# A change to a kernel

A Trainium2 kernel in Tile for eight cores. Each change is traced through the code before it is run; then its result is given, and at the end why.

## The reference

~~~python
import jax, jax.numpy as jnp
from jax import lax
import numpy as np
D_MODEL = 1024
BATCH = 1
SEQ = 1024
DEPTH = 1
N_HEADS = 8
HEAD_DIM = 64
ATTN_WIDTH = N_HEADS * HEAD_DIM
CONV_WIDTH = D_MODEL // 2
CONV_K = 3
FFN_CONV_K = 3
D_FF = 2816
Q_BLOCK = 128
N_MOD = 6
RMS_EPS = 1e-6
NEG_INF = -1e30
IN_SPLITS = [CONV_WIDTH, CONV_WIDTH, CONV_WIDTH,
             ATTN_WIDTH, ATTN_WIDTH, ATTN_WIDTH,
             N_HEADS,
             D_MODEL, D_MODEL]
IN_WIDTH = sum(IN_SPLITS)
IN_OFFSETS = list(np.cumsum(IN_SPLITS)[:-1])
kernel_name = "hybrid_shortconv_fox_convffn_adaln"
def rmsnorm(x, g):
    xf = x.astype(jnp.float32)
    inv = lax.rsqrt(jnp.mean(xf * xf, axis=-1, keepdims=True) + RMS_EPS)
    return (xf * inv).astype(x.dtype) * g
def causal_dwconv(u, w):
    K = w.shape[0]
    S = u.shape[1]
    up = jnp.pad(u, ((0, 0), (K - 1, 0), (0, 0)))
    out = up[:, 0:S, :] * w[0]
    for k in range(1, K):
        out = out + up[:, k:k + S, :] * w[k]
    return out
def forgetting_attention(q, k, v, log_f):
    B, S, H, hd = q.shape
    nb = S // Q_BLOCK
    scale = 1.0 / np.sqrt(hd)
    F = jnp.cumsum(log_f, axis=1)
    qb = q.reshape(B, nb, Q_BLOCK, H, hd).transpose(1, 0, 3, 2, 4)
    Fq = F.reshape(B, nb, Q_BLOCK, H).transpose(1, 0, 3, 2)
    kh = k.transpose(0, 2, 1, 3)
    vh = v.transpose(0, 2, 1, 3)
    Fk = F.transpose(0, 2, 1)
    kpos = jnp.arange(S)
    def one_block(args):
        i, qi, Fqi = args
        qpos = i * Q_BLOCK + jnp.arange(Q_BLOCK)
        s = jnp.einsum('bhqd,bhkd->bhqk', qi, kh).astype(jnp.float32) * scale
        s = s + (Fqi[..., None] - Fk[:, :, None, :])
        s = jnp.where(kpos[None, :] <= qpos[:, None], s, NEG_INF)
        p = jax.nn.softmax(s, axis=-1)
        return jnp.einsum('bhqk,bhkd->bhqd', p.astype(vh.dtype), vh)
    o = lax.map(one_block, (jnp.arange(nb), qb, Fq))
    return o.transpose(1, 0, 3, 2, 4).reshape(B, S, H * hd)
def setup_float32(seed: int = 0) -> dict:
    key = jax.random.key(0)
    ks = jax.random.split(key, 17)
    L = DEPTH
    def nrm(k, shape, s):
        return jax.random.normal(k, shape, jnp.float32) * s
    return {
        "x": nrm(ks[0], (BATCH, SEQ, D_MODEL), 1.0),
        "c": nrm(ks[1], (BATCH, D_MODEL), 1.0),
        "w_ada": nrm(ks[2], (L, D_MODEL, N_MOD * D_MODEL), 0.5 * D_MODEL ** -0.5),
        "b_ada": nrm(ks[3], (L, N_MOD * D_MODEL), 0.02),
        "norm1_g": 1.0 + nrm(ks[4], (L, D_MODEL), 0.02),
        "w_in": nrm(ks[5], (L, D_MODEL, IN_WIDTH), D_MODEL ** -0.5),
        "b_f": 3.0 + nrm(ks[6], (L, N_HEADS), 0.5),
        "conv_a_w": nrm(ks[7], (L, CONV_K, CONV_WIDTH), CONV_K ** -0.5),
        "q_norm_g": 1.0 + nrm(ks[8], (L, HEAD_DIM), 0.02),
        "k_norm_g": 1.0 + nrm(ks[9], (L, HEAD_DIM), 0.02),
        "w_branch_a": nrm(ks[10], (L, CONV_WIDTH, D_MODEL), CONV_WIDTH ** -0.5),
        "w_branch_b": nrm(ks[11], (L, ATTN_WIDTH, D_MODEL), ATTN_WIDTH ** -0.5),
        "w_out": nrm(ks[12], (L, D_MODEL, D_MODEL), D_MODEL ** -0.5),
        "norm2_g": 1.0 + nrm(ks[13], (L, D_MODEL), 0.02),
        "w_up": nrm(ks[14], (L, D_MODEL, 2 * D_FF), D_MODEL ** -0.5),
        "conv_ffn_w": nrm(ks[15], (L, FFN_CONV_K, 2 * D_FF), FFN_CONV_K ** -0.5),
        "w_down": nrm(ks[16], (L, D_FF, D_MODEL), D_FF ** -0.5),
    }
def reference_float32(x, c, w_ada, b_ada, norm1_g, w_in, b_f, conv_a_w, q_norm_g, k_norm_g,
              w_branch_a, w_branch_b, w_out, norm2_g, w_up, conv_ffn_w, w_down):
    B, S, _ = x.shape
    for l in range(DEPTH):
        mod = jnp.einsum('bd,de->be', jax.nn.silu(c), w_ada[l]) + b_ada[l]
        sh1, sc1, g1, sh2, sc2, g2 = jnp.split(mod, N_MOD, axis=-1)
        h = rmsnorm(x, norm1_g[l]) * (1.0 + sc1[:, None, :]) + sh1[:, None, :]
        proj = jnp.einsum('bsd,de->bse', h, w_in[l])
        cb, cc, cv, q, k, v, f_logit, ga, gb = jnp.split(proj, IN_OFFSETS, axis=-1)
        ya = cb * causal_dwconv(cc * cv, conv_a_w[l])
        q = rmsnorm(q.reshape(B, S, N_HEADS, HEAD_DIM), q_norm_g[l])
        k = rmsnorm(k.reshape(B, S, N_HEADS, HEAD_DIM), k_norm_g[l])
        v = v.reshape(B, S, N_HEADS, HEAD_DIM)
        log_f = jax.nn.log_sigmoid((f_logit + b_f[l]).astype(jnp.float32))
        yb = forgetting_attention(q, k, v, log_f)
        ya = jnp.einsum('bsc,cd->bsd', ya, w_branch_a[l])
        yb = jnp.einsum('bsc,cd->bsd', yb, w_branch_b[l])
        merged = jax.nn.sigmoid(ga) * ya + jax.nn.sigmoid(gb) * yb
        mix = jnp.einsum('bsd,de->bse', merged, w_out[l])
        x = x + g1[:, None, :] * mix
        h2 = rmsnorm(x, norm2_g[l]) * (1.0 + sc2[:, None, :]) + sh2[:, None, :]
        u = jnp.einsum('bsd,df->bsf', h2, w_up[l])
        u = causal_dwconv(u, conv_ffn_w[l])
        gate, val = jnp.split(u, 2, axis=-1)
        ff = jnp.einsum('bsf,fd->bsd', jax.nn.silu(gate) * val, w_down[l])
        x = x + g2[:, None, :] * ff
    return x
_drawn_inputs = setup_float32
def setup_float32(seed=0):
    import zlib
    import numpy as np
    out = dict(_drawn_inputs(seed))
    spreads = {}
    factors = {'norm1_g': 7.598,
     'b_f': 35.102,
     'q_norm_g': 64.0,
     'k_norm_g': 64.0,
     'norm2_g': 64.0,
     'w_branch_b': 3.641}
    for name, (base, spread) in spreads.items():
        noise = np.random.default_rng([zlib.crc32(name.encode()), seed]).standard_normal(out[name].shape)
        drawn = base * np.exp(spread * noise) if base else spread * noise
        out[name] = __import__('jax').numpy.asarray(drawn.astype(out[name].dtype))
    for name, factor in factors.items():
        out[name] = (out[name] * factor).astype(out[name].dtype)
    return out
def setup_inputs():
    return {k: jnp.asarray(v).astype(jnp.bfloat16) for k, v in setup_float32(0).items()}
def reference(**inputs):
    out = reference_float32(**{k: v.astype(jnp.float32) for k, v in inputs.items()})
    return jax.tree.map(lambda v: v.astype(jnp.bfloat16), out)
~~~

## The kernel

This version passes the check below.

~~~python
import concourse.bass as bass
import concourse.tile as tile
from concourse import mybir
from concourse.libnrt import CoreAddress
from concourse.replica_groups import get_dma_mask_from_physical, logical_to_physical_core_id
from contextlib import ExitStack
F32 = mybir.dt.float32
BF = mybir.dt.bfloat16
ALU = mybir.AluOpType
ACTF = mybir.ActivationFunctionType
AX = mybir.AxisListType
ET = mybir.EngineType
GROUPS = [list(range(8))]
EPS = 1e-6
LNEXP = "natural_log_exp_and_others"
SILU = "silu_and_others"
EXPTANH = "exp_and_others"
def input_shard_spec():
    w8 = ("core_a", "core_b", "hbm")
    return {
        "c": (None, w8),
        "w_ada": (None, w8, None),
    }
def kernel(tc, ins, outs):
    nc = tc.nc
    ve, sc, gp, pe, sp = nc.vector, nc.scalar, nc.gpsimd, nc.tensor, nc.sync
    x, out = ins["x"], outs[0]
    pid_sp = sp.partition_id()
    pid_v = ve.partition_id()
    pid_g = gp.partition_id()
    with ExitStack() as es:
        es.enter_context(nc.allow_low_precision(reason="bf16 operands"))
        es.enter_context(nc.allow_non_contiguous_dma(reason="small params"))
        wp = es.enter_context(tc.sbuf_pool(name="wp", bufs=1))
        wk = es.enter_context(tc.sbuf_pool(name="wk", bufs=2))
        pp = es.enter_context(tc.psum_pool(name="pp", bufs=1))
        es.enter_context(tc.manual_schedule(engines={ET.PE, ET.Activation, ET.DVE, ET.SP, ET.Pool}))
        def ps1(name):
            return pp.tile([128, 512], F32, name=name, tag="ps1", bufs=8)
        def psb(name):
            return pp.tile([128, 8, 128], BF, name=name, tag="ps1", bufs=8)
        def sb(shape, dt, name, tag=None):
            return wp.tile(shape, dt, name=name, tag=tag or name)
        xg = sb([128, 8, 8, 128], BF, "xg")
        mg0 = sb([128, 8, 16], F32, "mg0")
        mg1 = sb([128, 8, 32], F32, "mg1")
        yar = sb([128, 4, 130], BF, "yar")
        ybr = sb([128, 4, 130], BF, "ybr")
        gr = sb([128, 2, 8, 130], BF, "gr")
        first = es.enter_context(ExitStack())
        cc = first.enter_context(tc.collective(
            replica_groups=GROUPS, sems=11, shared_outs=[t[:] for t in (xg, mg0, mg1, yar, ybr, gr)]))
        nsem = iter(range(11))
        def send(dst, src, **pat):
            s = cc.sems[next(nsem)]
            inc = cc.remote_dma_broadcast_einops(dst, src, remote_sem=s, **pat)
            cc.wait_inc(s, inc, acquire=[dst])
        loaded = []
        def load(dst, src, free=False):
            if len(loaded) >= 3 and not free:
                gd = wk.tile([1, 2], BF, name="gd")
                sp.dma_start(out=gd[:], in_=loaded[-3])
            sp.dma_start(out=dst, in_=src)
            probe = dst
            while len(probe.shape) > 2:
                probe = probe[:, 0]
            loaded.append(probe[0:1, 0:2])
        def guard(src):
            gd = wk.tile([1, 2], src.dtype, name="gd0")
            sp.dma_start(out=gd[:, 0 : src.shape[1]], in_=src)
        c_sb = sb([128, 1], BF, "c_sb")
        sp.dma_start(out=c_sb[:], in_=ins["c"][0, :].rearrange("(p o) -> p o", o=1))
        wada0 = sb([128, 2048], BF, "wada0")
        sc.dma_start(out=wada0[:], in_=ins["w_ada"][0, :, 0:2048])
        sc.preload_act_table_set(LNEXP)
        xo = sb([128, 1024], BF, "xo", "kT")
        sp.dma_start(out=xo[:], in_=x[0, bass.ds(pid_sp * 128, 128), :])
        bfr = sb([128, 1], BF, "bfr")
        prmA = sb([56, 128], BF, "prmA")
        qkg = sb([128, 1], BF, "qkg")
        win = ins["w_in"][0].rearrange("(k p) e -> p k e", p=128)
        wq = sb([128, 8, 193], BF, "wq")
        def load_q(i, o):
            load(wq[:, :, 64 * i : 64 * i + 64], win[:, :, bass.ds(pid_sp * 64 + o, 64)])
        load_q(0, 1536)
        guard(wada0[0:1, 0:2])
        load_q(1, 2048)
        load_q(2, 2560)
        sp.dma_start(out=wq[:, :, 192:193], in_=win[:, :, bass.ds(pid_sp + 3072, 1)])
        hot = sb([128, 256], BF, "hot", "rb2")
        ve.memset(hot[:], 0.0)
        def warm(n):
            for _ in range(2 * n):
                p = ps1("warm")
                pe.matmul(p[:, 0:256], lhsT=hot[:, 0:128], rhs=hot[:], start=True, stop=True)
        warm(8)
        ident = sb([128, 128], BF, "ident")
        gp.memset(ident[:], 0.0)
        gp.affine_select(out=ident[:], in_=ident[:], compare_op=ALU.not_equal, fill=1.0, base=0,
                         pattern=[[-1, 128]], channel_multiplier=1)
        gp.dma_start(out=prmA[0:48, :], in_=ins["b_ada"][0].rearrange("(k p) -> k p", p=128))
        gp.dma_start(out=prmA[48:56, :], in_=ins["norm1_g"][0].rearrange("(k p) -> k p", p=128))
        gp.dma_start(out=qkg[0:64, :], in_=ins["q_norm_g"][0].rearrange("(p o) -> p o", o=1))
        gp.dma_start(out=qkg[64:128, :], in_=ins["k_norm_g"][0].rearrange("(p o) -> p o", o=1))
        gp.dma_start(out=bfr[:], in_=ins["b_f"][0:1, bass.ds(pid_g, 1)].to_broadcast([128, 1]))
        onesf = sb([128, 128], F32, "onesf")
        ve.memset(onesf[:], 1.0)
        meanb = sb([128, 128], BF, "meanb")
        ve.memset(meanb[:], 1.0 / 1024)
        blk = sb([128, 128], BF, "blk")
        ve.memset(blk[:], 0.0)
        ve.memset(blk[0:64, 0:64], 1.0 / 64)
        ve.memset(blk[64:128, 64:128], 1.0 / 64)
        epsc = sb([128, 1], F32, "epsc")
        ve.memset(epsc[:], EPS)
        vn = sb([128, 8, 65], BF, "vn")
        ve.memset(vn[:, :, 64:65], 1.0)
        f5 = sb([128, 8, 5], BF, "f5")
        ve.memset(f5[:, :, 0:2], 1.0)
        pre = sb([128, 9], F32, "pre")
        ve.memset(pre[:, 0:1], 0.0)
        cf = sb([128, 4], F32, "cf")
        ve.tensor_scalar(cf[:, 0:1], c_sb[:], -1.0, 80.0, ALU.mult, ALU.min)
        sc.activation(cf[:, 1:2], cf[:, 0:1], ACTF.Exp)
        ve.tensor_scalar(cf[:, 1:2], cf[:, 1:2], 1.0, None, ALU.add)
        ve.reciprocal(cf[:, 2:3], cf[:, 1:2])
        ve.tensor_tensor(cf[:, 3:4], cf[:, 2:3], c_sb[:], ALU.mult)
        chl = sb([128, 2], BF, "chl")
        ve.tensor_copy(chl[:, 0:1], cf[:, 3:4])
        ve.tensor_tensor(chl[:, 1:2], cf[:, 3:4], chl[:, 0:1], ALU.subtract)
        modT = sb([128, 48], F32, "modT")
        own0 = sb([128, 16], F32, "own0")
        own1 = sb([128, 32], F32, "own1")
        def mod_part(w, n, own):
            p = ps1("modp")
            for j in range(n):
                pe.matmul(p[:, 2 * j : 2 * j + 2], lhsT=w[:, 128 * j : 128 * j + 128], rhs=chl[:], start=True, stop=True)
            ve.tensor_reduce(out=own[:, 0:n], in_=p[:, 0 : 2 * n].rearrange("p (n t) -> p n t", t=2), axis=AX.X, op=ALU.add)
        mod_part(wada0, 16, own0)
        send(mg0[:], own0[:], repeat="R p f -> S p R f")
        xsq = sb([128, 1024], BF, "xsq", "qT")
        ssq = sb([128, 2], F32, "ssq")
        inv = sb([128, 2], F32, "inv")
        sc.activation(xsq[:, 0:512], xo[:, 0:512], ACTF.Square, accum_out=ssq[:, 0:1])
        ve.scalar_tensor_tensor(out=xsq[:, 512:1024], in0=xo[:, 512:1024], scalar=1.0, in1=xo[:, 512:1024],
                                op0=ALU.mult, op1=ALU.mult, accum_out=ssq[:, 1:2])
        warm(2)
        prmT = sb([128, 68], F32, "prmT")
        pt = psb("prmp")
        pe.transpose(pt[:, 0, 0:56], prmA[:], ident[0:56, 0:56])
        ve.tensor_tensor(inv[:, 0:1], ssq[:, 0:1], ssq[:, 1:2], ALU.add)
        ve.tensor_copy(prmT[:, 0:56], pt[:, 0, 0:56])
        sc.activation(inv[:, 1:2], inv[:, 0:1], ACTF.Ln, bias=epsc[:], scale=1.0 / 1024)
        sc.activation(inv[:, 1:2], inv[:, 1:2], ACTF.Exp, scale=-0.5)
        ve.tensor_reduce(out=modT[:, 0:16], in_=mg0[:].rearrange("p r n -> p n r"), axis=AX.X, op=ALU.add)
        ve.tensor_tensor(modT[:, 0:16], modT[:, 0:16], prmT[:, 0:16], ALU.add)
        a1 = sb([128, 8], F32, "a1")
        ve.scalar_tensor_tensor(out=a1[:], in0=modT[:, 8:16], scalar=1.0, in1=prmT[:, 48:56], op0=ALU.add, op1=ALU.mult)
        xn = sb([128, 1024], BF, "xn", "sqk")
        sc.activation(xn[:, 0:256], xo[:, 0:256], ACTF.Copy, scale=inv[:, 1:2])
        for c in (256, 640):
            ve.tensor_scalar(xn[:, c : c + 384], xo[:, c : c + 384], inv[:, 1:2], None, ALU.mult)
        wcr = sb([128, 8, 448], BF, "wcr")
        def load_g(k):
            load(wcr[:, k : k + 4, 192:448], win[:, k : k + 4, bass.ds(pid_sp * 256 + 3080, 256)], True)
        load_g(0)
        xh = sb([2, 1024], BF, "xh")
        sp.dma_start(out=xh[:], in_=x[0, bass.ds(((pid_sp + 7) % 8) * 128 + 126, 2), :])
        prmB = sb([55, 128], BF, "prmB")
        sp.dma_start(out=prmB[0:8, :], in_=ins["norm2_g"][0].rearrange("(k p) -> k p", p=128))
        for h in range(2):
            sp.dma_start(out=prmB[8:11, 64 * h : 64 * h + 64], in_=ins["conv_a_w"][0][:, bass.ds(pid_sp * 64, 64)])
        cfw = sb([44, 3, 128], BF, "cfw")
        ph = [psb(f"ph{k}") for k in range(8)]
        for k in range(8):
            pe.transpose(ph[k][:, 0, :], xn[:, 128 * k : 128 * k + 128], ident[:])
        h1 = sb([128, 8, 128], BF, "h1")
        for k in range(8):
            src = ph[k][:, 0, :]
            if k % 2:
                sc.activation(h1[:, k, :], src, ACTF.Identity, bias=modT[:, k : k + 1], scale=a1[:, k : k + 1])
            else:
                ve.tensor_scalar(h1[:, k, :], src, a1[:, k : k + 1], modT[:, k : k + 1], ALU.mult, ALU.add)
        for k0, k1 in ((0, 1), (1, 2), (2, 4), (4, 6), (6, 8)):
            send(xg[:, :, k0:k1, :], h1[:, k0:k1, :], repeat="R p k t -> S p R k t")
        identf = sb([128, 128], F32, "identf")
        ve.tensor_copy(identf[:], ident[:])
        qkgf = sb([128, 1], F32, "qkgf")
        ve.tensor_scalar(qkgf[0:64, :], qkg[0:64, :], 0.125, None, ALU.mult)
        ve.tensor_copy(qkgf[64:128, :], qkg[64:128, :])
        trif = sb([128, 128], F32, "trif")
        gp.affine_select(out=trif[:], in_=onesf[:], compare_op=ALU.is_ge, fill=0.0, base=0,
                         pattern=[[1, 128]], channel_multiplier=-1)
        bff = sb([128, 1], F32, "bff")
        ve.tensor_copy(bff[:], bfr[:])
        qT = sb([69, 1024], BF, "qT")
        kT = sb([69, 1024], BF, "kT")
        gp.memset(qT[64:69, :], 1.0)
        cmask = sb([128, 128], BF, "cmask")
        gp.memset(cmask[:], 0.0)
        gp.affine_select(out=cmask[:], in_=cmask[:], compare_op=ALU.is_ge, fill=-1e30, base=0,
                         pattern=[[-1, 128]], channel_multiplier=1)
        gp.memset(qT[64:66, :], 0.0)
        cmaskT = sb([128, 128], BF, "cmaskT")
        gp.memset(cmaskT[:], 0.0)
        gp.affine_select(out=cmaskT[:], in_=cmaskT[:], compare_op=ALU.is_ge, fill=-1e30, base=0,
                         pattern=[[1, 128]], channel_multiplier=-1)
        T = sb([128, 514], F32, "T")
        gp.memset(T[0:64, 0:2], 0.0)
        mall = sb([128, 8], F32, "mall")
        gp.memset(mall[:], 1.0)
        gp.memset(mall[:, 0:1], 0.0)
        m0 = sb([128, 1], F32, "m0")
        ve.tensor_copy(m0[:], mall[:, bass.ds(pid_v, 1)])
        yas = sb([64, 8, 130], BF, "yas")
        ybs = sb([64, 8, 130], BF, "ybs")
        gs = [sb([128, 8, 130], BF, f"gs{i}") for i in range(2)]
        for t in (yas, ybs, gs[0], gs[1]):
            gp.memset(t[:, 0, 0:2], 0.0)
        guard(h1[0:1, 7, 0:2])
        load_g(4)
        for i, o in enumerate((512, 1024, 0)):
            load(wcr[:, :, 64 * i : 64 * i + 64], win[:, :, bass.ds(pid_sp * 64 + o, 64)], True)
        sp.dma_start(out=cfw[:], in_=ins["conv_ffn_w"][0].rearrange("t (k p) -> k t p", p=128))
        wada1 = sb([128, 4096], BF, "wada1")
        for i in range(2):
            load(wada1[:, 2048 * i : 2048 * i + 2048], ins["w_ada"][0, :, 2048 + 2048 * i : 4096 + 2048 * i], True)
        wab = sb([128, 8, 1024], BF, "wab")
        for i, nme in enumerate(("w_branch_a", "w_branch_b")):
            for j in (0, 2):
                load(wab[:, 4 * i + j : 4 * i + j + 2, :],
                     ins[nme][0].rearrange("(q j) d -> q j d", j=4)[:, j : j + 2, :])
        wo = sb([128, 8, 1024], BF, "wo")
        wor = ins["w_out"][0].rearrange("(k p) d -> p k d", p=128)
        for k in range(0, 8, 2):
            load(wo[:, k : k + 2], wor[:, k : k + 2])
        wur = ins["w_up"][0].rearrange("(k p) (g f) -> p k g f", p=128, g=2)
        wdr = ins["w_down"][0].rearrange("(f p) d -> p f d", p=128)
        wu = [None] * 11
        wd = []
        def fill_up(w, i, gs=(0, 1)):
            for g in gs:
                load(w[:, :, g, :], wur[:, :, g, 256 * i : 256 * i + 256])
        def load_up(i, tag):
            wu[i] = sb([128, 8, 2, 256], BF, f"wu{i}", tag)
            fill_up(wu[i], i)
        def load_down(i, tag):
            w = sb([128, 22, 256], BF, f"wd{i}", tag)
            for f0, f1 in ((0, 11), (11, 22)):
                load(w[:, f0:f1, :], wdr[:, f0:f1, 256 * i : 256 * i + 256])
            wd.append(w)
        for i in range(2):
            load_up(i, None)
        wu[2] = sb([128, 8, 2, 256], BF, "wu2")
        fill_up(wu[2], 2)
        wu[3] = sb([128, 8, 2, 256], BF, "wu3")
        fill_up(wu[3], 3, (0,))
        xown = sb([128, 8, 130], BF, "xown")
        def residual():
            pt = psb("xtp")
            for k in range(8):
                pe.transpose(pt[:, k, :], xo[:, 128 * k : 128 * k + 128], ident[:])
            ve.tensor_copy(xown[:, :, 2:130], pt[:])
        def residual_halo():
            pt = psb("xhp")
            for k in range(8):
                pe.transpose(pt[:, k, 0:2], xh[:, 128 * k : 128 * k + 128], ident[0:2, 0:2])
            ve.tensor_copy(xown[:, :, 0:2], pt[:, :, 0:2])
        pqk = [ps1(f"pqk{h}") for h in range(2)]
        sqk = sb([128, 1024], BF, "sqk")
        rst = sb([128, 1024], F32, "rst")
        nfl = sb([128, 8], F32, "nfl")
        pvf = [ps1(f"pvf{h}") for h in range(2)]
        def qkvf(*ks):
            for h in range(2):
                for k in ks:
                    pe.matmul(pqk[h][:], lhsT=wq[:, k, 0:128], rhs=xg[:, 4 * h : 4 * h + 4, k, :],
                              start=k == 0, stop=k == 7)
            for b in range(8):
                for k in ks:
                    pe.matmul(pvf[b // 4][:, 65 * (b % 4) : 65 * (b % 4) + 65], lhsT=xg[:, b, k, :], rhs=wq[:, k, 128:193],
                              start=k == 0 and b % 4 == 0, stop=k == 7 and b % 4 == 3)
        def qk_norm(h):
            cs = slice(512 * h, 512 * h + 512)
            pv = ps1("pss")
            pe.matmul(pv[:], lhsT=blk[:], rhs=sqk[:, cs], start=True, stop=True)
            sc.activation(rst[:, cs], pv[:], ACTF.Ln, bias=epsc[:])
            sc.activation(rst[:, cs], rst[:, cs], ACTF.Exp, scale=-0.5)
        def qk_put(h):
            cs = slice(512 * h, 512 * h + 512)
            ve.scalar_tensor_tensor(out=qT[0:64, cs], in0=pqk[h][0:64, :], scalar=qkgf[0:64, :], in1=rst[0:64, cs],
                                    op0=ALU.mult, op1=ALU.mult)
            ve.scalar_tensor_tensor(out=kT[0:64, cs], in0=pqk[h][64:128, :], scalar=qkgf[64:128, :],
                                    in1=rst[64:128, cs], op0=ALU.mult, op1=ALU.mult)
        def vf_put(h):
            hb = slice(4 * h, 4 * h + 4)
            pr = pvf[h][:, 0:260].rearrange("p (b e) -> p b e", e=65)
            ve.tensor_scalar(nfl[:, hb], pr[:, :, 64], bff[:], -1.0, ALU.add, ALU.mult)
            ve.tensor_copy(vn[:, hb, 0:64], pr[:, :, 0:64])
        def proj(p, c0, n, h):
            for k in range(8):
                pe.matmul(p, lhsT=wcr[:, k, c0 : c0 + n], rhs=xg[:, 4 * h : 4 * h + 4, k, :], start=k == 0, stop=k == 7)
        cvn = sb([128, 512], F32, "cvn")
        y = sb([128, 512], F32, "y")
        def conv_in(h):
            p = ps1("cvp")
            proj(p[:], 0, 128, h)
            me, ot = (slice(0, 64), slice(64, 128)) if h == 0 else (slice(64, 128), slice(0, 64))
            sc.copy(cvn[me, :], p[ot, :])
            def fin():
                ve.tensor_tensor(T[me, 2:514], p[me, :], cvn[me, :], ALU.mult)
            return fin
        def gates(g, h, mid=None):
            p = ps1("gat")
            for k in range(8):
                if mid and k == 4:
                    mid()
                pe.matmul(p[:], lhsT=wcr[:, k, 192 + 128 * g : 320 + 128 * g], rhs=xg[:, 4 * h : 4 * h + 4, k, :],
                          start=k == 0, stop=k == 7)
            def fin():
                sc.copy(gs[g][:, 4 * h : 4 * h + 4, 2:130], p[:].rearrange("p (s f) -> p s f", f=128))
            return fin
        def gates_send(g):
            ve.tensor_copy(gs[g][:, 1:8, 0:2], gs[g][:, 0:7, 128:130])
            send(gr[:, g], gs[g][:], rearrange="R p S f -> S p R f")
        sg = sb([128, 2, 8, 130], F32, "sg")
        def tanh(g):
            sc.activation(sg[:, g], gr[:, g], ACTF.Tanh, scale=0.5)
        residual()
        warm(5)
        for ks in ((0,), (1,), (2, 3), (4, 5), (6, 7)):
            qkvf(*ks)
        for h in range(2):
            sc.activation(sqk[:, 512 * h : 512 * h + 512], pqk[h][:], ACTF.Square)
            vf_put(h)
        lf = sb([128, 8], F32, "lf")
        tf = sb([128, 8], F32, "tf")
        sc.activation(tf[:], nfl[:], ACTF.Abs)
        sc.activation(tf[:], tf[:], ACTF.Exp, scale=-1.0)
        sc.activation(tf[:], tf[:], ACTF.Ln, bias=1.0)
        ve.scalar_tensor_tensor(out=lf[:], in0=nfl[:], scalar=0.0, in1=tf[:], op0=ALU.max, op1=ALU.add)
        ve.tensor_tensor_scan(out=pre[:, 1:9], data0=onesf[:, 0:8], data1=lf[:], initial=0.0, op0=ALU.mult, op1=ALU.add)
        qk_norm(0)
        qk_norm(1)
        fr = sb([128, 8], F32, "fr")
        def cum():
            pc = ps1("cum")
            pe.matmul(pc[:, 0:8], lhsT=trif[:], rhs=lf[:], start=True, stop=False)
            pe.matmul(pc[:, 0:8], lhsT=onesf[:], rhs=pre[:, 0:8], start=False, stop=True)
            ve.tensor_copy(f5[:, :, 2], pc[:, 0:8])
            ve.tensor_tensor(fr[:], pc[:, 0:8], f5[:, :, 2], ALU.subtract)
            ve.tensor_copy(f5[:, :, 3], fr[:])
            ve.tensor_tensor(f5[:, :, 4], fr[:], f5[:, :, 3], ALU.subtract)
        nm = sb([128, 8], F32, "nm")
        nmh = sb([128, 8, 2], BF, "nmh")
        PT = sb([128, 12, 512], BF, "PT")
        nm2 = sb([128, 4, 2], F32, "nm2")
        def row_max(i):
            n = 128 * (i + 1)
            for c0 in range(0, n, 512):
                S = ps1("S")
                cn = min(512, n - c0)
                last = c0 + cn == n
                pe.matmul(S[:, 0:cn], lhsT=qT[:, 128 * i : 128 * i + 128], rhs=kT[:, c0 : c0 + cn],
                          start=True, stop=not last)
                if last:
                    pe.matmul(S[:, cn - 128 : cn], lhsT=ident[:], rhs=cmask[:], start=False, stop=True)
                dst = nm[:, i : i + 1] if n <= 512 else nm2[:, i - 4, c0 // 512 : c0 // 512 + 1]
                ve.tensor_reduce(out=dst, in_=S[:, 0:cn], axis=AX.X, op=ALU.max, negate=True)
        def split_max(h):
            hb = slice(4 * h, 4 * h + 4)
            if h:
                ve.tensor_tensor(nm[:, hb], nm2[:, :, 0], nm2[:, :, 1], ALU.min)
            ve.tensor_copy(nmh[:, hb, 0], nm[:, hb])
            ve.tensor_tensor(nmh[:, hb, 1], nm[:, hb], nmh[:, hb, 0], ALU.subtract)
        def put_max(h):
            p = ps1("nmp")
            for b4 in range(4):
                pe.matmul(p[64:66, 128 * b4 : 128 * b4 + 128], lhsT=nmh[:, 4 * h + b4, :], rhs=ident[:], start=True, stop=True)
            sc.copy(qT[64:66, 512 * h : 512 * h + 512], p[64:66, :])
        def attend(h, fill=()):
            fill = list(fill)
            nj = 4 * h + 4
            o = ps1("o")
            ov = o[:, 0:260].rearrange("p (b e) -> p b e", e=65)
            def av(j):
                for b in range(max(0, j - 4 * h), 4):
                    pe.matmul(ov[:, b, :], lhsT=PT[:, 4 * h + j, 128 * b : 128 * b + 128], rhs=vn[:, j, :],
                              start=j == 0 and b == 0, stop=j == nj - 1 and b == 3)
            for j in range(nj):
                q0 = max(0, 128 * j - 512 * h)
                s = ps1("sT")
                diag = 128 * j >= 512 * h
                pe.matmul(s[:, q0:512], lhsT=kT[:, 128 * j : 128 * j + 128], rhs=qT[:, 512 * h + q0 : 512 * h + 512],
                          start=True, stop=not diag)
                if diag:
                    pe.matmul(s[:, q0 : q0 + 128], lhsT=ident[:], rhs=cmaskT[:], start=False, stop=True)
                sc.activation(PT[:, 4 * h + j, q0:512], s[:, q0:512], ACTF.Exp)
                if fill:
                    fill.pop(0)()
                if j > 1:
                    av(j - 2)
            for f in fill:
                f()
            av(nj - 2)
            av(nj - 1)
            rl = sb([128, 4], F32, f"rl{h}")
            on = sb([128, 4, 64], BF, f"on{h}")
            def norm():
                ve.reciprocal(rl[:], ov[:, :, 64])
                ve.tensor_tensor(on[:], ov[:, :, 0:64], rl[:].unsqueeze(2).to_broadcast([128, 4, 64]), ALU.mult)
            def put():
                pt = psb("onp")
                for b in range(4):
                    pe.transpose(pt[0:64, b, :], on[:, b, :], ident[:])
                ve.tensor_copy(ybs[:, 4 * h : 4 * h + 4, 2:130], pt[0:64, 0:4, :])
                if h == 0:
                    ve.tensor_copy(ybs[:, 1:5, 0:2], ybs[:, 0:4, 128:130])
                else:
                    ve.tensor_copy(ybs[:, 5:8, 0:2], ybs[:, 4:7, 128:130])
            return norm, put
        g00 = gates(0, 0, cum)
        qk_put(0)
        def forget():
            pf = [ps1(f"fT{h}") for h in range(2)]
            for b in range(8):
                pe.matmul(pf[b // 4][64:69, 128 * (b % 4) : 128 * (b % 4) + 128], lhsT=f5[:, b, :], rhs=ident[:], start=True, stop=True)
            sc.copy(kT[64:69, 0:512], pf[0][64:69, :])
            sc.copy(kT[64:69, 512:1024], pf[1][64:69, :])
        g00()
        qk_put(1)
        g01 = gates(0, 1, forget)
        g01()
        sc.preload_act_table_set(EXPTANH)
        for i in range(4):
            row_max(i)
        split_max(0)
        gates_send(0)
        c0 = conv_in(0)
        mod_part(wada1, 32, own1)
        send(mg1[:], own1[:], repeat="R p f -> S p R f")
        put_max(0)
        row_max(4)
        row_max(5)
        a0 = attend(0, [lambda: None, lambda: row_max(6), lambda: row_max(7)])
        tanh(0)
        split_max(1)
        c1 = conv_in(1)
        prmp = psb("prmp2")
        pe.transpose(prmp[:, 0, 0:11], prmB[0:11, :], ident[0:11, 0:11])
        ve.tensor_copy(prmT[:, 56:67], prmp[:, 0, 0:11])
        put_max(1)
        ve.tensor_reduce(out=modT[:, 16:48], in_=mg1[:].rearrange("p r n -> p n r"), axis=AX.X, op=ALU.add)
        ve.tensor_tensor(modT[:, 16:48], modT[:, 16:48], prmT[:, 16:48], ALU.add)
        a2 = sb([128, 8], F32, "a2")
        ve.scalar_tensor_tensor(out=a2[:], in0=modT[:, 32:40], scalar=1.0, in1=prmT[:, 56:64], op0=ALU.add, op1=ALU.mult)
        a2m = sb([128, 8], F32, "a2m")
        ve.tensor_scalar(a2m[:], a2[:], m0[:], None, ALU.mult)
        om = sb([128, 2], F32, "om")
        ve.tensor_scalar(om[:], m0[:].to_broadcast([128, 2]), -1.0, 1.0, ALU.mult, ALU.add)
        shm = sb([128, 8], F32, "shm")
        ve.tensor_scalar(shm[:], modT[:, 24:32], om[:, 0:1], -1.0, ALU.mult, ALU.mult)
        xab = sb([128, 8, 133], BF, "xab")
        ve.tensor_copy(xab[:, :, 130:133], modT[:, 24:32].unsqueeze(2).to_broadcast([128, 8, 3]))
        rb2 = sb([128, 133], F32, "rb2t")
        ve.memset(rb2[:, 130:133], 1.0)
        g1h = sb([128, 8], F32, "g1h")
        ve.tensor_scalar(g1h[:], modT[:, 16:24], 0.5, None, ALU.mult)
        dgm = sb([128, 8, 128], BF, "dgm", "sqk")
        ve.scalar_tensor_tensor(out=dgm[:], in0=ident[:].unsqueeze(1).to_broadcast([128, 8, 128]), scalar=1024.0,
                                in1=g1h[:].unsqueeze(2).to_broadcast([128, 8, 128]), op0=ALU.mult, op1=ALU.mult)
        g1r = sb([128, 1024], BF, "g1r", "wada1")
        def g1_row():
            for h in range(2):
                p = ps1("g1p")
                pe.matmul(p[:], lhsT=meanb[:], rhs=dgm[:, 4 * h : 4 * h + 4, :], start=True, stop=True)
                sc.copy(g1r[:, 512 * h : 512 * h + 512], p[:])
        def scale_out(eng, k, h=None):
            cs = slice(0, 1024) if h is None else slice(512 * h, 512 * h + 512)
            eng.tensor_tensor(wo[:, k, cs], wo[:, k, cs], g1r[:, cs], ALU.mult)
        c0()
        a0[0]()
        c1()
        ve.tensor_copy(T[64:128, 0:2], T[0:64, 512:514])
        ve.tensor_scalar(y[:], T[:, 2:514], prmT[:, 66:67], None, ALU.mult)
        ve.scalar_tensor_tensor(out=y[:], in0=T[:, 1:513], scalar=prmT[:, 65:66], in1=y[:], op0=ALU.mult, op1=ALU.add)
        ve.scalar_tensor_tensor(out=y[:], in0=T[:, 0:512], scalar=prmT[:, 64:65], in1=y[:], op0=ALU.mult, op1=ALU.add)
        pcb = ps1("cbp")
        def cb(k0):
            for k in range(k0, k0 + 2):
                for h in range(2):
                    pe.matmul(pcb[64 * h : 64 * h + 64, :], lhsT=wcr[:, k, 128:192], rhs=xg[:, 4 * h : 4 * h + 4, k, :],
                              start=k == 0, stop=k == 7)
        g10 = gates(1, 0)
        g10()
        def conv_out():
            for h in range(2):
                hp = slice(64 * h, 64 * h + 64)
                ve.tensor_tensor(yas[:, 4 * h : 4 * h + 4, 2:130], pcb[hp, :].rearrange("p (s f) -> p s f", f=128),
                                 y[hp, :].rearrange("p (s f) -> p s f", f=128), ALU.mult)
            ve.tensor_copy(yas[:, 1:8, 0:2], yas[:, 0:7, 128:130])
            send(yar[:], yas[:], rearrange="R (p j) S f -> S (R p) j f", sizes=dict(p=16, j=4))
        def last_gates():
            gates(1, 1)()
            gates_send(1)
        cfT = sb([128, 3, 44], F32, "cfT")
        def taps():
            pt = psb("cfp")
            for t in range(3):
                pe.transpose(pt[:, t, 0:44], cfw[:, t, :], ident[0:44, 0:44])
            ve.tensor_copy(cfT[:], pt[:, 0:3, 0:44])
        def conv_gate():
            cb(6)
            for h in range(2):
                scale_out(gp, 7, h)
            conv_out()
        def more():
            for k in (0, 2, 4):
                scale_out(ve, k)
            for h in range(2):
                scale_out(gp, 5, h)
            for h in range(2):
                scale_out(gp, 3, h)
            last_gates()
            a0[1]()
            scale_out(ve, 6)
        def halo():
            residual_halo()
        def start():
            cb(2)
            g1_row()
        a1 = attend(1, [lambda: cb(0), start, lambda: cb(4), conv_gate, more])
        ma = sb([128, 8, 130], BF, "ma", "wada0")
        mg = sb([128, 8, 130], BF, "mg", "kT")
        view = lambda t: t[:].rearrange("p (r i) e -> p i r e", i=2)
        def branch(b, src, i, r0):
            p = ps1("br")
            pr = p[:, 0:260].rearrange("p (s e) -> p s e", e=130)
            for s in range(2):
                d = 2 * (r0 + s) + i
                for j in range(4):
                    pe.matmul(pr[:, s, :], lhsT=wab[:, 4 * b + j, 128 * d : 128 * d + 128], rhs=src[:, j, :],
                              start=j == 0, stop=j == 3)
            return pr
        QS = ((0, 0), (0, 2), (1, 0), (1, 2))
        a1[0]()
        mas = []
        for i, r0 in QS:
            pr = branch(0, yar, i, r0)
            if i == 0 and r0 == 0:
                a1[1]()
                send(ybr[:], ybs[:], rearrange="R (p j) S f -> S (R p) j f", sizes=dict(p=16, j=4))
                guard(ybs[0:1, 7, 128:130])
                fill_up(wu[3], 3, (1,))
                for n in (4, 5):
                    load_up(n, None)
                load_up(6, "wcr")
                load_down(0, "wada1")
                tanh(1)
                sc.preload_act_table_set(LNEXP)
                for h in range(2):
                    scale_out(gp, 1, h)
            mas.append((i, r0, pr))
        taps()
        halo()
        pos = [ps1(f"po{i}") for i in range(4)]
        for d in range(8):
            pe.matmul(pos[d // 2][:, 130 * (d % 2) : 130 * (d % 2) + 130], lhsT=ident[:], rhs=xown[:, d, :],
                      start=d % 2 == 0, stop=False)
        warm(1)
        for i, r0, pr in mas:
            ve.scalar_tensor_tensor(out=view(ma)[:, i, r0 : r0 + 2, :], in0=sg[:, i, r0 : r0 + 2, :], scalar=1.0, in1=pr,
                                    op0=ALU.add, op1=ALU.mult)
        mbs = []
        def merge(n):
            i, r0 = QS[n]
            ve.tensor_tensor(view(mg)[:, i, r0 : r0 + 2, :], mbs[n][:], view(ma)[:, i, r0 : r0 + 2, :], ALU.add)
        for n, (i, r0) in enumerate(QS):
            pr = branch(1, ybr, i, r0)
            mbs.append(wk.tile([128, 2, 130], BF, name="mb", tag="mb"))
            ve.scalar_tensor_tensor(out=mbs[n][:], in0=sg[:, i, 4 + r0 : 6 + r0, :], scalar=1.0, in1=pr,
                                    op0=ALU.add, op1=ALU.mult)
            if n:
                merge(n - 1)
        merge(3)
        first.close()
        og = [sb([128, 7, 256], BF, f"og{c}", t) for c, t in enumerate(("wada0", "cvn", "y", "gr"))]
        cc = es.enter_context(tc.collective(replica_groups=GROUPS, shared_outs=[t[:] for t in og], sems=4, stream="out"))
        wu78 = sb([128, 2, 8, 2, 256], BF, "wu78", "wab")
        for i in (7, 8):
            wu[i] = wu78[:, i - 7]
            fill_up(wu[i], i)
        x2T = sb([128, 8, 130], F32, "x2T", "rst")
        sq2 = sb([128, 8, 130], BF, "sq2", "sqk")
        KO = (0, 2, 4, 6, 1, 3, 5, 7)
        def out_mm(d, k):
            pe.matmul(pos[d // 2][:, 130 * (d % 2) : 130 * (d % 2) + 130], lhsT=wo[:, k, 128 * d : 128 * d + 128],
                      rhs=mg[:, k, :], start=False, stop=k == 7 and d % 2 == 1)
        for k in KO[:4]:
            for d in range(8):
                out_mm(d, k)
        pov = [p[:, 0:260].rearrange("p (s e) -> p s e", e=130) for p in pos]
        for r in range(4):
            for k in KO[4:]:
                for d in (2 * r, 2 * r + 1):
                    out_mm(d, k)
            pr2 = slice(2 * r, 2 * r + 2)
            sc.activation(sq2[:, pr2, :], pov[r], ACTF.Square)
            ve.tensor_tensor(xab[:, pr2, 0:130], pov[r], a2[:, pr2].unsqueeze(2).to_broadcast([128, 2, 130]), ALU.mult)
            ve.scalar_tensor_tensor(out=xab[:, pr2, 0:2], in0=xab[:, pr2, 0:2], scalar=m0[:],
                                    in1=shm[:, pr2].unsqueeze(2).to_broadcast([128, 2, 2]), op0=ALU.mult, op1=ALU.add)
        aT = [sb([128, 11, 128], BF, f"aT{i}", t) for i, t in enumerate(("wq", "xown"))]
        def up_mm(js, src, n, mid=None):
            ps = [ps1("up") for _ in js]
            ks = range(8) if mid else (0, 1, 2, 3, 6, 7, 4, 5)
            for k in ks:
                if mid and k in mid:
                    mid[k]()
                for j, p in zip(js, ps):
                    for g in range(2):
                        pe.matmul(p[:, n * g : n * g + n],
                                  lhsT=wu[j // 2][:, k, g, 128 * (j % 2) : 128 * (j % 2) + 128], rhs=src[:, k, 0:n],
                                  start=k == 0 and g == 0, stop=k == ks[-1] and g == 1)
            return [p[:, 0 : 2 * n].rearrange("p (s e) -> p s e", e=n) for p in ps]
        h2 = sb([128, 8, 130], BF, "h2", "qT")
        pss2 = ps1("ss2")
        def meansq(k0, k1):
            for k in range(k0, k1):
                pe.matmul(pss2[:, 0:130], lhsT=meanb[:], rhs=sq2[:, k, :], start=k == 0, stop=k == 7)
        def norm2():
            meansq(0, 8)
            for r in (0, 1):
                sc.copy(x2T[:, 2 * r : 2 * r + 2, :], pov[r])
            sc.activation(rb2[:, 0:130], pss2[:, 0:130], ACTF.Ln, bias=epsc[:])
            sc.activation(rb2[:, 0:130], rb2[:, 0:130], ACTF.Exp, scale=-0.5)
            for r in (2, 3):
                sc.copy(x2T[:, 2 * r : 2 * r + 2, :], pov[r])
            sc.preload_act_table_set(SILU)
            ve.scalar_tensor_tensor(out=rb2[:, 0:2], in0=rb2[:, 0:2], scalar=m0[:], in1=om[:], op0=ALU.mult, op1=ALU.add)
            xs = {}
            def mul(e, k):
                xs[k] = wk.tile([128, 2, 130], F32, name="xs", tag="xg" if e is gp else "xs", bufs=1 if e is gp else 2)
                e.tensor_tensor(xs[k][:], xab[:, k : k + 2, 0:130], rb2[:, 0:130].unsqueeze(1).to_broadcast([128, 2, 130]), ALU.mult)
            def add(e, k):
                e.tensor_tensor(h2[:, k : k + 2, :], xs[k][:], modT[:, 24 + k : 26 + k].unsqueeze(2).to_broadcast([128, 2, 130]), ALU.add)
            mul(gp, 6)
            add(gp, 6)
            mul(ve, 0)
            mul(ve, 2)
            add(ve, 0)
            add(ve, 2)
            mul(ve, 4)
            add(ve, 4)
        def scaled(pr):
            v = wk.tile([128, 2, 133], F32, name="v")
            ve.tensor_tensor(v[:], pr, rb2[:].unsqueeze(1).to_broadcast([128, 2, 133]), ALU.mult)
            return v
        def up(j, pr):
            raw = j < NRAW
            n = 131 if raw else 128
            u = wk.tile([128, 2, 131], F32, name="u", bufs=3)
            w = lambda g, tap: cfT[:, tap, 22 * g + j : 22 * g + j + 1]
            for g in range(2):
                sc.activation(u[:, g, 0:n], pr[:, g, 2 : 2 + n], ACTF.Copy, scale=w(g, 2))
            third = NRAW <= j and j % 2 == 1
            if third:
                u3 = wk.tile([128, 128], F32, name="u3")
                sc.activation(u3[:], pr[:, 1, 0:128], ACTF.Copy, scale=w(1, 0))
            for t in (1, 0):
                for g in range(1 if third and t == 0 else 2):
                    ve.scalar_tensor_tensor(out=u[:, g, 0:n], in0=pr[:, g, t : t + n], scalar=w(g, t), in1=u[:, g, 0:n],
                                            op0=ALU.mult, op1=ALU.add)
            def fin():
                sl = wk.tile([128, 128], F32, name="sl", bufs=3)
                u1 = u[:, 1, 0:128]
                if third:
                    gp.tensor_tensor(u1, u1, u3[:], ALU.add)
                if raw:
                    sc.activation(sl[:], u[:, 0, 0:128], ACTF.Silu, bias=u[:, 0, 130:131])
                    gp.tensor_scalar(u1, u1, u[:, 1, 130:131], None, ALU.add)
                else:
                    sc.activation(sl[:], u[:, 0, 0:128], ACTF.Silu)
                gp.tensor_tensor(aT[j // 11][:, j % 11, :], sl[:], u1, ALU.mult)
            return fin
        pend = None
        NRAW = 3
        head = up_mm(range(NRAW), xab, 133, {3: norm2})
        for j in range(22):
            if j < NRAW:
                if j == 0:
                    vs = [scaled(head[0]), scaled(head[1])]
                f = up(j, vs[j])
                if j == 0:
                    vs.append(scaled(head[2]))
            else:
                f = up(j, up_mm((j,), h2, 130)[0])
            if pend:
                pend()
            pend = f
            if j == 3:
                load_up(9, "wu0")
                load_up(10, "wu1")
                for i, t in enumerate(("PT", "xg", "wo")):
                    load_down(i + 1, t)
        pend()
        obt = sb([128, 4, 256], BF, "ob", "kT")
        ob = [obt[:, c, :] for c in range(4)]
        of = {}
        def put(d):
            pt = psb("otp")
            pe.transpose(pt[:, 0, :], of[d][:], ident[:])
            sc.copy(ob[d // 2][:, 128 * (d % 2) : 128 * (d % 2) + 128], pt[:, 0, :])
        def dn(d, p, j0, j1):
            for j in range(j0, j1):
                pe.matmul(p[:, 0:128], lhsT=wd[d // 2][:, j, 128 * (d % 2) : 128 * (d % 2) + 128],
                          rhs=aT[j // 11][:, j % 11, :], start=j == 0, stop=j == 21)
        def dn_put(d, p):
            of[d] = wk.tile([128, 128], BF, name="of")
            ve.scalar_tensor_tensor(out=of[d][:], in0=p[:, 0:128], scalar=modT[:, 40 + d : 41 + d],
                                    in1=x2T[:, d, 2:130], op0=ALU.mult, op1=ALU.add)
        pd = [ps1(f"dn{d}") for d in range(4)]
        for d in range(4):
            dn(d, pd[d], 0, 18)
        for d in range(4):
            dn(d, pd[d], 18, 22)
            dn_put(d, pd[d])
            if d > 1:
                put(d - 2)
        for d in range(4, 8):
            p = ps1("dn")
            dn(d, p, 0, 22)
            put(d - 2)
            dn_put(d, p)
        put(6)
        put(7)
        for arm in tc.SwitchCoreId([ET.Pool, ET.SP], n=128):
            r = arm.logical % 8
            phys = [logical_to_physical_core_id(arm.logical - r + q, arm.node_id_4) for q in range(8)]
            root = CoreAddress.from_physical(phys[0])
            masks = [get_dma_mask_from_physical(phys[q], phys[0]) for q in range(1, 8)]
            if r == 0:
                cc.wait_entry_barrier(synchronizes=[og[0][:]])
            for c in range(4):
                if r:
                    cc.remote_dma(og[c][:, r - 1, :], ob[c], remote_sem=cc.sems[c], pid=root.pnc,
                                  routing_id=root.rid, dma_engine_mask=masks[r - 1])
                else:
                    cols = out[0][:, 256 * c : 256 * c + 256].rearrange("(r p) d -> p r d", p=128)
                    sp.dma_start(out=cols[:, 0, :], in_=ob[c])
                    cc.wait_inc(cc.sems[c], sum(m.bit_count() for m in masks), acquire=[og[c][:]])
                    sp.dma_start(out=cols[:, 1:8, :], in_=og[c][:])
~~~

## The check

Each version is built for the chip and then run in the instruction-level simulator with its race detector on. The run must end, and the outputs must be finite and agree with the reference within bounds. A version can fail by a data race, a semaphore race, a deadlock, NaN or inf, wrong values, a read of memory that it has not written, or a refusal by the build. The simulator fills memory that was never written with NaN and refuses most reads of bytes that still belong to an earlier tile. Tile gives a tile its slot at its first write; tiles of one tag take their slots in the order in which the code first writes them, while other ready work may be reordered; a deadlock over slots is found when the kernel is built.

## Change 1, to the kernel above

~~~diff
--- before.py
+++ after.py
@@ -74,7 +74,8 @@
         sc.dma_start(out=wada0[:], in_=ins["w_ada"][0, :, 0:2048])
         sc.preload_act_table_set(LNEXP)
         xo = sb([128, 1024], BF, "xo", "kT")
-        sp.dma_start(out=xo[:], in_=x[0, bass.ds(pid_sp * 128, 128), :])
+        for h in range(2):
+            sp.dma_start(out=xo[:, 512 * h : 512 * h + 512], in_=x[0, bass.ds(pid_sp * 128, 128), 512 * h : 512 * h + 512])
         bfr = sb([128, 1], BF, "bfr")
         prmA = sb([56, 128], BF, "prmA")
         qkg = sb([128, 1], BF, "qkg")
@@ -139,20 +140,23 @@
         mod_part(wada0, 16, own0)
         send(mg0[:], own0[:], repeat="R p f -> S p R f")
         xsq = sb([128, 1024], BF, "xsq", "qT")
-        ssq = sb([128, 2], F32, "ssq")
+        ssq = sb([128, 4], F32, "ssq")
         inv = sb([128, 2], F32, "inv")
-        sc.activation(xsq[:, 0:512], xo[:, 0:512], ACTF.Square, accum_out=ssq[:, 0:1])
-        ve.scalar_tensor_tensor(out=xsq[:, 512:1024], in0=xo[:, 512:1024], scalar=1.0, in1=xo[:, 512:1024],
-                                op0=ALU.mult, op1=ALU.mult, accum_out=ssq[:, 1:2])
+        for h in range(2):
+            c = 512 * h
+            sc.activation(xsq[:, c : c + 256], xo[:, c : c + 256], ACTF.Square, accum_out=ssq[:, 2 * h : 2 * h + 1])
+            ve.scalar_tensor_tensor(out=xsq[:, c + 256 : c + 512], in0=xo[:, c + 256 : c + 512], scalar=1.0,
+                                    in1=xo[:, c + 256 : c + 512], op0=ALU.mult, op1=ALU.mult,
+                                    accum_out=ssq[:, 2 * h + 1 : 2 * h + 2])
         warm(2)
         prmT = sb([128, 68], F32, "prmT")
         pt = psb("prmp")
         pe.transpose(pt[:, 0, 0:56], prmA[:], ident[0:56, 0:56])
-        ve.tensor_tensor(inv[:, 0:1], ssq[:, 0:1], ssq[:, 1:2], ALU.add)
-        ve.tensor_copy(prmT[:, 0:56], pt[:, 0, 0:56])
+        ve.tensor_reduce(out=inv[:, 0:1], in_=ssq[:], axis=AX.X, op=ALU.add)
         sc.activation(inv[:, 1:2], inv[:, 0:1], ACTF.Ln, bias=epsc[:], scale=1.0 / 1024)
         sc.activation(inv[:, 1:2], inv[:, 1:2], ACTF.Exp, scale=-0.5)
         ve.tensor_reduce(out=modT[:, 0:16], in_=mg0[:].rearrange("p r n -> p n r"), axis=AX.X, op=ALU.add)
+        ve.tensor_copy(prmT[:, 0:56], pt[:, 0, 0:56])
         ve.tensor_tensor(modT[:, 0:16], modT[:, 0:16], prmT[:, 0:16], ALU.add)
         a1 = sb([128, 8], F32, "a1")
         ve.scalar_tensor_tensor(out=a1[:], in0=modT[:, 8:16], scalar=1.0, in1=prmT[:, 48:56], op0=ALU.add, op1=ALU.mult)
@@ -163,7 +167,6 @@
         wcr = sb([128, 8, 448], BF, "wcr")
         def load_g(k):
             load(wcr[:, k : k + 4, 192:448], win[:, k : k + 4, bass.ds(pid_sp * 256 + 3080, 256)], True)
-        load_g(0)
         xh = sb([2, 1024], BF, "xh")
         sp.dma_start(out=xh[:], in_=x[0, bass.ds(((pid_sp + 7) % 8) * 128 + 126, 2), :])
         prmB = sb([55, 128], BF, "prmB")
@@ -201,10 +204,6 @@
         gp.affine_select(out=cmask[:], in_=cmask[:], compare_op=ALU.is_ge, fill=-1e30, base=0,
                          pattern=[[-1, 128]], channel_multiplier=1)
         gp.memset(qT[64:66, :], 0.0)
-        cmaskT = sb([128, 128], BF, "cmaskT")
-        gp.memset(cmaskT[:], 0.0)
-        gp.affine_select(out=cmaskT[:], in_=cmaskT[:], compare_op=ALU.is_ge, fill=-1e30, base=0,
-                         pattern=[[1, 128]], channel_multiplier=-1)
         T = sb([128, 514], F32, "T")
         gp.memset(T[0:64, 0:2], 0.0)
         mall = sb([128, 8], F32, "mall")
@@ -218,6 +217,7 @@
         for t in (yas, ybs, gs[0], gs[1]):
             gp.memset(t[:, 0, 0:2], 0.0)
         guard(h1[0:1, 7, 0:2])
+        load_g(0)
         load_g(4)
         for i, o in enumerate((512, 1024, 0)):
             load(wcr[:, :, 64 * i : 64 * i + 64], win[:, :, bass.ds(pid_sp * 64 + o, 64)], True)
@@ -386,24 +386,26 @@
             def av(j):
                 for b in range(max(0, j - 4 * h), 4):
                     pe.matmul(ov[:, b, :], lhsT=PT[:, 4 * h + j, 128 * b : 128 * b + 128], rhs=vn[:, j, :],
-                              start=j == 0 and b == 0, stop=j == nj - 1 and b == 3)
-            for j in range(nj):
+                              start=j == js[0] and b == 0, stop=j == js[-1] and b == 3)
+            js = [*range(4 * h, nj), *range(4 * h)]
+            for n, j in enumerate(js):
                 q0 = max(0, 128 * j - 512 * h)
                 s = ps1("sT")
-                diag = 128 * j >= 512 * h
                 pe.matmul(s[:, q0:512], lhsT=kT[:, 128 * j : 128 * j + 128], rhs=qT[:, 512 * h + q0 : 512 * h + 512],
-                          start=True, stop=not diag)
-                if diag:
-                    pe.matmul(s[:, q0 : q0 + 128], lhsT=ident[:], rhs=cmaskT[:], start=False, stop=True)
+                          start=True, stop=True)
                 sc.activation(PT[:, 4 * h + j, q0:512], s[:, q0:512], ACTF.Exp)
+                if 128 * j >= 512 * h:
+                    pd = PT[:, 4 * h + j, q0 : q0 + 128]
+                    gp.affine_select(out=pd, in_=pd, compare_op=ALU.is_ge, fill=0.0, base=0, pattern=[[1, 128]],
+                                     channel_multiplier=-1)
                 if fill:
                     fill.pop(0)()
-                if j > 1:
-                    av(j - 2)
+                if n > 1:
+                    av(js[n - 2])
             for f in fill:
                 f()
-            av(nj - 2)
-            av(nj - 1)
+            av(js[-2])
+            av(js[-1])
             rl = sb([128, 4], F32, f"rl{h}")
             on = sb([128, 4, 64], BF, f"on{h}")
             def norm():
~~~

### Trace

1. The diff in order.
 - `xo` (tag "kT") is loaded by two SP DMAs of 512 columns.
 - `ssq` grows from 2 to 4 F32 columns. The squares become four 256-column pieces, and `inv[:, 0:1]` becomes a `tensor_reduce` over four columns.
 - `tensor_copy(prmT[:, 0:56], ...)` moves behind the `mg0` reduce.
 - `load_g(0)` moves from before `xh` to just after `guard(h1...)`.
 - `cmaskT` and its two Pool instructions go.
 - `attend` visits the keys in the order `js`. The mask matmul is replaced by a Pool `affine_select`, in place on `PT`, after Exp. The `av` flags and indices follow `js`.

2. `xo` halves: h=0 writes columns 0:512 and h=1 writes 512:1024, from the same 128 rows. Together they cover the tile before `xn`, `residual` and the squares read it. The later `kT` tile still takes the slot after `xo`'s readers. This place closes on coverage.

3. Squares, by hand:
 - h=0, c=0: ACT takes 0:256 into ssq column 0, and DVE takes 256:512 into column 1.
 - h=1, c=512: ACT takes 512:768 into column 2, and DVE takes 768:1024 into column 3.

 All four columns are written before `ve.tensor_reduce(out=inv[:, 0:1], in_=ssq[:], ...)`. Shapes are [128,4] to [128,1], F32, in SBUF. The growth is 8 bytes per partition. The sum of squares is unchanged, and Tile inserts the ACT-to-DVE wait.

4. Could the later `prmT` copy starve PE of a PSUM slot? The ps1 ring has 8 slots. `prmp` is followed by `ph0`..`ph7`, so `ph7` reuses `prmp`'s slot. The DVE order is reduce of `mg0`, the copy, `modT`, `a1`, then `xn`. The `ph` transposes need `xn`, so the copy precedes them on DVE anyway. The `mg0` data come from each core's earlier `own0`, which needs neither `prmT` nor `ph`. Columns 0:16 and 48:56 of `prmT` are read only after the copy. No cycle forms.

5. `load_g(0)`: the `loaded` list was q0, q1, q2, g0, g4 and still is, because `guard` does not append. So each later `loaded[-3]` names the same source. `wcr[:, 0:4, 192:448]` is written before `conv_in`, `gates` and `cb`, which stand much later. The new SP position follows the `h1` guard, and `h1` depends on no `wcr`. This closes.

6. Removed `cmaskT`: its two remaining uses were the mask matmul and its own fill, and both are gone. `cmask` stays for `row_max`. The local name `pd` inside `attend` does not touch the later list `pd = [ps1(...)]`.

7. Loop of `attend`:
 - h=0: js = 0,1,2,3.
 - h=1: js = 4,5,6,7,0,1,2,3. At n=0, j=4, q0=0 and PT row 8; n=3, j=7, q0=384, row 11; n=4, j=0, q0=0, row 4; n=7, j=3, row 7.

 `av(js[n-2])` covers the first six, and the last two calls cover 2 and 3. Does `start` clear a partial sum? Only j=4, b=0 has it, and it is the first matmul in that bank. By the Trainium skill's PSUM page it clears the written bits of the bank, so b=1..3 of j=4 overwrite and later ones add. j=5 starts at b=1, whose bit is set by then. Stop falls on j=3, b=3. For j=7 only b=3 is read, columns 384:512, which Exp wrote. No unwritten bytes are read.

8. Direction of the select: partition is the key p, column is the query f, and the value is f - p with `is_ge`. So keys with p <= f are kept and the others become 0.0. This is the predicate that `cmaskT` had. The operand is bf16 in SBUF, legal on Pool. Input and output are the same partitions, so each Q7 core stays in its own rows.

9. Could Pool block, now that `av` waits for it? In attend(0) Pool's earlier work includes the mg1 and gate sends, whose sources precede attend(0) on every core. In attend(1) the four selects come at n=0..3, and the fourth is issued before `conv_gate` at n=3. So they stand ahead of `scale_out(gp, 7)` and the `yar` send. `av(4)` at n=2 waits on the first select only. No deadlock or race appears, since Tile orders ACT write, Pool rewrite and PE read.

10. What does Exp see now? Before, the masked corner held about -1e30 and gave 0. Now `sc.activation(PT[...], s[:, q0:512], ACTF.Exp)` gets raw scores less the row maximum. `row_max` takes that maximum with `cmask` applied, so only over keys at or before the query. A future key is not bounded by it.
 Numbers: `q_norm_g` and `k_norm_g` are scaled by 64. A normalised row has length about 8·64 = 512, so q·k/8 is about 32768 times a cosine. Over 64 dimensions the cosine spreads by about 1/8, so scores spread by about 4000. For query 0 the maximum is key 0 alone, and the 127 other keys of its block include many that lie thousands higher. The forget term F_q - F_k is also non-negative for a later key. Exp overflows fp32 above about 88, and the Trainium skill's ScalarE page gives +Inf for a +Inf input and has high saturation. So Exp writes inf into the diagonal blocks' upper corner, in nearly every block.

11. Is inf carried on? `affine_select` replaces by fill and does not multiply, so the corner would be 0.0 before `av` reads it, and the output would be finite. The kept entries are at most about 1, so the arithmetic itself stays right. What remains is the inf written by the ACT instruction itself, a non-finite value on the way, on every schedule. Whether the run stops at an intermediate value is not settled by the printed lines.

12. Weighing: the order of `js`, the flags, the PSUM ring, the moved load and the Pool queue all close. The one standing fault is the overflow in Exp before the select, certain with these factors. The forecast is that inf is met on the way at the first diagonal block of `attend(0)`. The counter-case is that the select erases it before `av` reads it and the output comes out right.

Verdict before the run: it produces NaN or inf (chance of passing: 42 in 100).

### Result

The version produced NaN or inf.

~~~text
concourse.bass_interp.WorkerFailure: Worker process crashed during simulation: 1 (exit code 1), 2 (exit code 1), 3 (exit code 1), 4 (exit code 1), 5 (exit code 1), 6 (exit code 1), 7 (exit code 1), 8 (exit code 1)
Worker 1 raised bass_rust.NonfiniteError: dt.float32@sT_677_set:[[512, 128], [1, 512]]_acted has 341 nonfinite elements, 0.52032470703125%
(The other workers' errors are in this exception's `raised`, and on stderr.)
~~~

## Trying a fix

Step 10 found it, and step 11's open point is settled: the NonfiniteError names `sT_677_set` in its `_acted` form, so 341 of 128 × 512 elements (0.52 percent) count at the Exp itself. A repair must bound the diagonal scores before Exp, with the Pool select kept.

~~~diff
--- before.py
+++ after.py
@@ -394,4 +394,6 @@
                 pe.matmul(s[:, q0:512], lhsT=kT[:, 128 * j : 128 * j + 128], rhs=qT[:, 512 * h + q0 : 512 * h + 512],
                           start=True, stop=True)
+                if 128 * j >= 512 * h:
+                    ve.tensor_scalar(s[:, q0 : q0 + 128], s[:, q0 : q0 + 128], 60.0, None, ALU.min)
                 sc.activation(PT[:, 4 * h + j, q0:512], s[:, q0:512], ACTF.Exp)
                 if 128 * j >= 512 * h:
~~~

With the 128 diagonal columns capped at 60.0, Exp gives at most about 1.1e26, finite in F32 and bf16. Kept scores lie near or below 0, so the cap leaves them alone, and the select still zeroes the rest. The new risk is one DVE write in PSUM between matmul and Exp. It stands in program order on every queue and adds no tile, so no cycle over slots is expected. A second hidden fault is the smaller worry. Chance of passing: 90 in 100.

The patched version passed the check.

The run confirms that capping the diagonal scores at 60.0 before Exp removes the non-finite result, and that the key order `js` and the Pool select pass with it; the patched version was not run on a chip. The patch cures the fault that the message reports, with no wait beyond those of its own instruction: each diagonal block's Exp now waits for a DVE write, which itself stands behind the DVE work ahead of it in the queue. By the code the cap changes no value that `av` reads, since the select zeroes every entry that it lowers; it removes what the check objects to, and not a wrong output. The mask matmul before Exp is another place, at the price of the select.

## Why change 1 failed

The deciding rule comes from the message: an activation's own non-finite result (the `_acted` form) stops the run, even if a later instruction overwrites it. Before the change the `cmaskT` matmul put about -1e30 into the corner, so Exp gave 0 there.

On a chip only the checker objects: the select fills 0.0 over the corner before `av` reads it, and the kept entries are at most about 1.

The trace in hindsight. The forecast was right, and step 10 decided it. Step 11 left open whether an intermediate inf stops the run; the message settles that it does. Its view that the output would stay finite without a cap is not run, since the patched version caps the scores. One step is false in its words. Step 4 says "The `ph` transposes need `xn`, so the copy precedes them on DVE anyway"; `ph0` and `ph1` read `xn` columns 0:256, written by `sc.activation`, so only `ph2` to `ph7` wait for DVE's part. Its result stands, since `ph7` is the one that step 4 has reusing `prmp`'s slot. Step 10's "nearly every block" is a guess, as the run shows one. Its "upper corner" holds with queries as rows; in `PT`, whose partitions are keys, the masked entries lie below the diagonal.

To carry over. When a causal mask moves from before an Exp to after it, check whether the subtracted maximum also covers the masked scores; if it covers only the kept ones, Exp can overflow, and this simulator stops there even if the value is later overwritten.
